# A change to a kernel

A Trainium2 kernel in Tile. Each change is traced through the code before it is run; then its result is given, and at the end why.

## The inputs

From the reference program:

~~~python
D_MODEL = 1024
BATCH = 1
SEQ = 512
DEPTH = 1
PLE_DIM = 256
NORM_EPS = 1e-6
DA_HEADS = 4
DA_HEAD_DIM = 64
DA_V_DIM = 2 * DA_HEAD_DIM
DA_QK = DA_HEADS * 2 * DA_HEAD_DIM
DA_WIDTH = DA_HEADS * DA_V_DIM
DA_IN_WIDTH = 2 * DA_QK + DA_WIDTH
ROPE_THETA = 500000.0
ROT_DIM = DA_HEAD_DIM // 4
Q_BLOCK = 128
RW_HEAD = 64
RW_WIDTH = D_MODEL - DA_WIDTH
RW_HEADS = RW_WIDTH // RW_HEAD
DECAY_LORA = 64
AAA_LORA = 64
GATE_LORA = 128
RW_IN_WIDTH = 3 * RW_WIDTH + DECAY_LORA + AAA_LORA + GATE_LORA
RW_GN_EPS = 64e-5
IN_WIDTH = DA_IN_WIDTH + RW_IN_WIDTH
PEER_HEADS = 8
N_KEYS = 128
N_EXPERTS = N_KEYS * N_KEYS
PEER_TOPK = 16
PEER_QDIM = 256
PEER_HALF = PEER_QDIM // 2
TOKEN_BLOCK = 128
kernel_name = "hymba_diffattn_rwkv7_peer_block"
~~~

The reference program's inputs, by name, type and shape:

~~~text
x: float32 [1, 512, 1024]
p: float32 [1, 1, 512, 256]
positions: int32 [1, 512]
norm_mix_g: float32 [1, 1024]
w_in: float32 [1, 1024, 3328]
lam_q1: float32 [1, 64]
lam_k1: float32 [1, 64]
lam_q2: float32 [1, 64]
lam_k2: float32 [1, 64]
da_subln_g: float32 [1, 128]
rw_mu: float32 [1, 1792]
rw_w0: float32 [1, 512]
rw_w_up: float32 [1, 64, 512]
rw_a0: float32 [1, 512]
rw_a_up: float32 [1, 64, 512]
rw_g_up: float32 [1, 128, 512]
rw_k_k: float32 [1, 512]
rw_k_a: float32 [1, 512]
rw_r_k: float32 [1, 8, 64]
rw_ln_g: float32 [1, 512]
rw_ln_b: float32 [1, 512]
w_out: float32 [1, 1024, 1024]
norm_ffn_g: float32 [1, 1024]
peer_w_q: float32 [1, 1024, 2048]
peer_sub_keys: float32 [1, 8, 2, 128, 128]
peer_u: float32 [1, 16384, 1024]
peer_v: float32 [1, 16384, 1024]
norm_ple_g: float32 [1, 1024]
ple_gate_w: float32 [1, 1024, 1024]
ple_proj_w: float32 [1, 256, 1024]
norm_final_g: float32 [1024]
~~~

## The kernel

This version passes the check below. Parts that the changes do not touch are left out, as marked.

~~~python
import math
from contextlib import ExitStack
import numpy as np
import concourse.bass as bass
import concourse.tile as tile
from concourse import mybir
F32 = mybir.dt.float32
F32R = mybir.dt.float32r
F16 = mybir.dt.float16
I32 = mybir.dt.int32
U32 = mybir.dt.uint32
AF = mybir.ActivationFunctionType
OP = mybir.AluOpType
AX = mybir.AxisListType
PSUM = bass.MemoryType.PSUM
T = 512
D = 1024
NB = 4
KC = 8
RW0 = 1536
LORA0 = 3072
NEG = -3.0e38
EPS = 1e-6
# ... lines 24 to 36 stand in the diff
        self.dbg = dbg or {}
        self.flip = 0
    def debug(self, name, src, dst=None):
        if name in self.dbg:
            self.nc.sync.dma_start(self.a[name] if dst is None else dst, src)
# ... lines 42 to 50 left out
    def pool(self, ctx, name, bufs=1, **kw):
        if kw.get("space") != bass.MemoryType.DRAM:
            kw["reuse_waits"] = "tile"
        return ctx.enter_context(self.tc.tile_pool(name=name, bufs=bufs, **kw))
    def load_bcast(self, pool, name, n, **kw):
        t = pool.tile([128, n], F32, name="b_" + name, **kw)
        self.nc.sync.dma_start(t, bcast_row(self.a[name], n))
        return t
    def rsqrt(self, pool, x, cols, name):
        nc = self.nc
        half = pool.tile([128, cols], F32, name=name + "h")
# ... lines 62 to 67 left out
        for _ in range(3):
# ... lines 69 to 76 left out
    def behind(self, i, first):
        self.tc.add_manual_dep(i.ins, first.ins.name, mybir.DependencyInfo(
# ... lines 79 to 85 left out
    def split_later(self, hi, lo, src, eng=None, g=None):
        nc = self.nc
        eng = eng or nc.vector
# ... lines 89 to 98 left out
    def split(self, *args, **kw):
        self.split_later(*args, **kw)()
    def transpose_split(self, psum, xn, hi, lo, t0=0, k_to=0, tag="tp"):
        nc = self.nc
        nk = xn.shape[1] // 128
        for k0 in range(0, nk, 4):
            kn = min(4, nk - k0)
            ps = psum.tile([128, 4, 128], F32, name="tps", tag=tag)
            for k in range(kn):
                nc.tensor.transpose(ps[:, k, :], xn[:, (k0 + k) * 128:(k0 + k + 1) * 128], self.ident)
            d = slice(k_to + k0, k_to + k0 + kn)
            self.split(hi[:, d, t0:t0 + 128], lo[:, d, t0:t0 + 128], ps[:, :kn, :])
    def fetch(self, src, pattern=None):
        raw = self.wp.tile([128, D], F32, name="wraw", tag="raw", bufs=3)
        n = 1
        for x in src.shape[1:]:
            n *= x
        self.nc.sync.dma_start(raw[:, :n] if len(src.shape) == 2 else
                               raw[:, :n].rearrange("p (k n) -> p k n", k=src.shape[1]), src)
        return raw[:, :n]
    def halves_of(self, n):
        whi = self.wp.tile([128, D], F32R, name="whi", tag="hi", bufs=2)
        wlo = self.wp.tile([128, D], F32R, name="wlo", tag="lo", bufs=2)
        return whi[:, :n], wlo[:, :n]
    def halves(self, raw, eng=None):
        whi, wlo = self.halves_of(raw.shape[1])
        self.split(whi, wlo, raw, eng)
        return whi, wlo
    def stream(self, w, c0, n, nk=KC, eng=None, g=None):
        for k in range(0, nk, 2):
            raw = self.fetch(w[k * 128:(k + 2) * 128, c0:c0 + n].rearrange("(k p) n -> p k n", k=2))
            if g is None:
                hi, lo = self.halves(raw, eng)
            else:
                hi, lo = self.halves_of(raw.shape[1])
            for j in range(2):
                s = slice(j * n, (j + 1) * n)
# ... lines 136 to 142 stand in the diff
            if midway and k == nk // 2:
                midway()
            for b in range(NB):
                s = slice(b * 128, b * 128 + 128)
                o = accs[b][:, :n]
# ... lines 148 to 155 stand in the diff
            raw = self.fetch(w[k * 128:(k + 1) * 128, :])
            if k < 2:
                hi, lo = self.halves_of(raw.shape[1])
            else:
                hi = pool.tile([128, D], F32R, name=f"rhi{k}")
                lo = pool.tile([128, D], F32R, name=f"rlo{k}")
            self.split(hi, lo, raw, eng[k % len(eng)] if eng else None, None if g is None else g[:, k:k + 1])
            out.append((hi, lo))
        return out
    def proj_block(self, psum, hi, lo, w, consume, bufs=4):
        for e in range(2):
            self.proj_parts(psum, [(hi, lo, e)], w, [lambda ps: consume(e, ps)], bufs)
    def proj_parts(self, psum, parts, w, consumers, bufs=4):
        nc = self.nc
        outs = [psum.tile([128, 512], F32, name="accr", tag="acc", bufs=bufs) for _ in parts]
        for k, (whi, wlo) in enumerate(w):
            for o, (hi, lo, e) in zip(outs, parts):
                d = slice(512 * e, 512 * e + 512)
                hk, lk = (x[k // 4][:, k % 4] if isinstance(x, list) else x[:, k] for x in (hi, lo))
                nc.tensor.matmul(o, hk, whi[:, d], start=(k == 0), stop=False)
                nc.tensor.matmul(o, hk, wlo[:, d], start=False, stop=False)
                nc.tensor.matmul(o, lk, whi[:, d], start=False, stop=(k == len(w) - 1))
        for o, consume in zip(outs, consumers):
            consume(o)
# ... lines 180 to 247 left out
    def rope_tables(self, pool, tmp):
# ... lines 249 to 262 left out
        def f(name):
            return tmp.tile([128, n], F32, name=name)
        def parts(v, bits, k=3):
# ... lines 266 to 291 left out
        for step, nme in ((2.0 ** 20, "h2"), (2.0 ** 9, "h1")):
            h = high(x0, step, nme)
            c = parts(math.remainder(step, 2 * math.pi), 12)
            y = f(nme + "y")
            nc.vector.tensor_scalar(y, h, c[0] / step, None, op0=OP.mult)
            reduce(y, nme)
            for cc in c[1:]:
                nc.vector.scalar_tensor_tensor(y, h, cc / step, y, op0=OP.mult, op1=OP.add)
# ... lines 300 to 309 left out
        w = f("xw")
        nc.vector.tensor_scalar(x0, x0, math.pi / 2, None, op0=OP.add)
        nc.vector.tensor_scalar(w, x0, math.pi, -2 * math.pi, op0=OP.is_gt, op1=OP.mult)
        nc.vector.tensor_add(x0, x0, w)
# ... lines 314 to 322 stand in the diff
        zt = {}
        mu = self.p2("mu")
        nc.sync.dma_start(mu[:, :n], bcast_row(self.a["rw_mu"][:, g0:g0 + n], n))
        def consume(b, ps):
            z = self.p2("z")
            zt[b] = z
            nc.scalar.activation(z[:, :n], ps, AF.Copy, scale=rs[:, b:b + 1])
            zp = self.p2("zp")
# ... lines 331 to 338 left out
            nc.gpsimd.tensor_tensor(o, z[:, :n], zp[:, :n], op=OP.add)
            zs[b] = o
        return zs, consume
    def rw_keys(self, k):
        nc, sm, p2 = self.nc, self.small, self.p2
        kk = p2("kk")
        self.behind(nc.vector.tensor_mul(kk, k, self.k_k), self.last_lo)
        sq = p2("ksq")
        self.behind(nc.scalar.activation(sq, kk, AF.Square), self.last_hi)
        nr = sm.tile([128, 8], F32, name="knr")
        nc.vector.tensor_reduce(nr, sq.rearrange("p (h i) -> p h i", h=8), axis=AX.X, op=OP.add)
        nr = self.rsqrt(sm, nr, 8, "knx")
        nc.vector.tensor_scalar(nr, nr, 1e12, None, op0=OP.min)
        kk3 = kk.rearrange("p (h i) -> p h i", h=8)
        nc.vector.tensor_tensor(kk3, kk3, nr[:, :, None].to_broadcast([128, 8, 64]), op=OP.mult)
        return kk
    def rw_prepare(self, b, psum, r, k, v, kk, lx, st):
# ... lines 356 to 361 stand in the diff
        nc.tensor.transpose(pt[0:64, 0, :], lx[:, 0:64], ident)
        nc.tensor.transpose(pt[0:64, 1, :], lx[:, 64:128], ident)
        nc.tensor.transpose(pt[:, 2, :], lx[:, 128:256], ident)
# ... lines 365 to 367 left out
        st["lg"] = sm.tile([128, 128], F32, name="lg", bufs=NB)
        nc.vector.tensor_copy(st["lg"], pt[:, 2, :])
        p1 = psum.tile([128, 512], F32, name="plw", tag="mm")
        nc.tensor.matmul(p1, lw[:, 0, :], self.w_up, start=True, stop=True)
        sw = p2("sw")
        nc.scalar.activation(sw, p1, AF.Sigmoid)
        pa = psum.tile([128, 512], F32, name="pla", tag="mm")
        nc.tensor.matmul(pa, lw[:, 1, :], self.a_up, start=True, stop=True)
        aa = p2("aa")
        nc.scalar.activation(aa, pa, AF.Sigmoid)
        pc = psum.tile([128, 512], F32, name="pcum", tag="mm")
        nc.tensor.matmul(pc, self.tri_le, sw, start=True, stop=True)
        e_in, e_inv, e_ex, e_end = p2("e_in"), p2("e_inv"), p2("e_ex"), p2("e_end")
        nc.vector.scalar_tensor_tensor(e_ex, sw, EXPH, pc, op0=OP.mult, op1=OP.add)
# ... lines 382 to 384 left out
        pr = psum.tile([128, 512], F32, name="prem", tag="mm")
        nc.tensor.matmul(pr, self.tri_gt, sw, start=True, stop=True)
        nc.scalar.activation(e_end, pr, AF.Exp)
        pp = psum.tile([128, 4, 4], F32, name="ppc", tag="tp")
        for m in range(4):
            nc.tensor.matmul(pp[:, m, :], sw[:, m * 128:(m + 1) * 128], self.chunk_ind, start=True, stop=True)
        st["pc"] = sm.tile([128, 4, 4], F32, name="pcc", bufs=NB)
        nc.scalar.activation(st["pc"], pp, AF.Exp)
        yield
        ka = p2("ka")
        nc.vector.scalar_tensor_tensor(ka, aa, 1.0, self.k_a, op0=OP.subtract, op1=OP.mult)
        k2 = k
        nc.vector.scalar_tensor_tensor(k2, ka, 1.0, k, op0=OP.add, op1=OP.mult)
        bon = p2("bon")
        nc.gpsimd.tensor_tensor(bon, r, k2, op=OP.mult)
        nc.gpsimd.tensor_tensor(bon, bon, self.r_k, op=OP.mult)
        st["bonus"] = sm.tile([128, 8], F32, name="bonus", bufs=NB)
        nc.vector.tensor_reduce(st["bonus"], bon.rearrange("p (h i) -> p h i", h=8), axis=AX.X, op=OP.add)
# ... lines 403 to 405 left out
        nc.vector.tensor_mul(rt, r, e_in)
        nc.vector.tensor_mul(aa, aa, kk)
        yield
# ... lines 409 to 416 stand in the diff
        yield
        art = p4("art", [128, 4, 2, 128])
        bet, ktt = p2("beT"), p2("ktT")
        st["rtT"] = p2("rtT", [128, 4, 128])
        for src, dst in ((be, bet), (al, art[:, :, 0, :]), (rt, art[:, :, 1, :]), (kt, ktt)):
# ... lines 422 to 424 left out
            if dst is bet or dst is ktt:
                nc.scalar.activation(dst, pt.rearrange("p m t -> p (m t)"), AF.Copy)
            else:
                nc.scalar.activation(dst, pt, AF.Copy)
                if src is rt:
                    nc.vector.tensor_copy(st["rtT"], pt)
        yield
        aab, aak, ark = (p4(x, [128, 8, 128]) for x in ("aab", "aak", "ark"))
        st["arb"] = p4("arb", [128, 8, 128])
        for lhs, d0, d1 in ((bet, aab, st["arb"]), (ktt, aak, ark)):
            for m2 in range(2):
                for s in range(2):
# ... lines 437 to 442 left out
                    h = slice(4 * m2 + s, 4 * m2 + s + 3, 2)
                    nc.vector.tensor_tensor(d0[:, h, :], ps[:, :, 0, :],
                                            self.mask2[:, None, 0, :].to_broadcast([128, 2, 128]), op=OP.mult)
                    nc.vector.tensor_tensor(d1[:, h, :], ps[:, :, 1, :],
                                            self.mask2[:, None, 1, :].to_broadcast([128, 2, 128]), op=OP.mult)
            yield
            if lhs is bet:
                for c in range(4):
                    q = slice(32 * c, 32 * c + 32)
                    ad = self.ad[b // 2]
                    dst = bass.AP(tensor=ad.tensor, offset=ad.offset + (b % 2 * 32 + c * 8) * 1024,
                                  ap=[[32, 32], [1024, 8], [1, 32]])
                    nc.sync.dma_start(dst, aab[q, :, 32 * c:32 * c + 32])
        for x, dram in ((aak, self.d_xg[b][:, 512:1024]), (ark, self.d_yk[b])):
            pg = psum.tile([128, 8, 64], F32, name="pg", tag="mm")
            for h in range(8):
                nc.tensor.matmul(pg[:, h, :], x[:, h, :], v[:, h * 64:h * 64 + 64], start=True, stop=True)
            g = p2("akv")
            nc.scalar.activation(g, pg.rearrange("p h v -> p (h v)"), AF.Copy)
            nc.sync.dma_start(dram, g)
# ... lines 463 to 482 stand in the diff
        nc.gpsimd.memset(tt, 0.0)
        for c in range(4):
            q = slice(32 * c, 32 * c + 32)
            td = self.td[b // 2]
            src = bass.AP(tensor=td.tensor, offset=td.offset + (b % 2 * 32 + c * 8) * 1024,
                          ap=[[32, 32], [1024, 8], [1, 32]])
# ... lines 489 to 498 stand in the diff
            for h in range(4):
                d = slice((4 * q + h) * 64, (4 * q + h) * 64 + 64)
# ... lines 501 to 506 stand in the diff
            pm = psum.tile([128, 4, 64], F32, name="pmt", tag="mm")
            for h in range(8):
                m, o = h // 2, 64 * (h % 2)
                nc.tensor.matmul(pm[o:o + 64, m, :], wu[q, 0, h, :], st["bh"][q, h * 64:h * 64 + 64],
                                 start=True, stop=True)
            nc.scalar.activation(mt[:, c, :, :], pm, AF.Copy)
        st["mt"] = mt
        pr = psum.tile([128, 4, 128], F32, name="prp", tag="mm")
        for h in range(8):
            m, o = h // 2, 64 * (h % 2)
            nc.tensor.matmul(pr[o:o + 64, m, :], wu[:, 0, h, :], st["arb"][:, h, :], start=True, stop=True)
        nc.vector.tensor_tensor(st["rtT"], pr, st["rtT"], op=OP.add)
        st["rp"] = st["rtT"]
    def rw_states(self, b, st, s_in, psum):
        nc = self.nc
        st["s"] = []
        s = s_in
        for c in range(4):
# ... lines 525 to 542 stand in the diff
            else:
                for h in range(8):
                    m, o = h // 2, 64 * (h % 2)
                    nc.tensor.matmul(ps[o:o + 64, m, :], st["mt"][o:o + 64, c, m, :], s[o:o + 64, m, :],
                                     start=False, stop=(m == 3), skip_group_check=True)
                nc.vector.tensor_tensor(new, s, st["pc"][:, :, c, None].to_broadcast([128, 4, 64]), op=OP.mult)
                nc.vector.tensor_tensor(new, ps, new, op=OP.add)
            s = new
            yield
        st["after"] = s
    def rw_out(self, b, st, psum, out):
        nc = self.nc
        sm = self.small
        p3 = psum.tile([128, 512], F32, name="plg", tag="mm")
        nc.tensor.matmul(p3, st["lg"], self.g_up, start=True, stop=True)
        g = self.p2("rwg")
        nc.scalar.activation(g, p3, AF.Copy)
        bv = self.p2("bv", [128, 8, 64])
        nc.gpsimd.tensor_tensor(bv, st["v"].rearrange("p (h v) -> p h v", h=8),
                                st["bonus"][:, :, None].to_broadcast([128, 8, 64]), op=OP.mult)
# ... lines 563 to 565 left out
        yk = st["yk"].rearrange("p (h v) -> p h v", h=8)
        for par in range(2):
            py = psum.tile([128, 4, 64], F32, name="py", tag="mm")
# ... lines 569 to 582 left out
        nc.vector.tensor_reduce(mean, y, axis=AX.X, op=OP.add)
# ... lines 584 to 588 left out
        nc.vector.tensor_reduce(var, sq, axis=AX.X, op=OP.add)
# ... lines 590 to 616 left out
    def da_block(self, b, qT, kT, vs, psum, out):
        nc = self.nc
        nk = (b + 1) * 128
        sm = self.small
        av = []
        for h in range(4):
# ... lines 623 to 636 left out
            nc.vector.scalar_tensor_tensor(p[0][:, :nk], p[1][:, :nk], st[:, 3:4], p[0][:, :nk], op0=OP.mult,
                                           op1=OP.add)
# ... lines 639 to 641 left out
            if h % 2 == 0:
                ah2 = self.p4("ah", [128, 2, 4, 128])
            ah = ah2[:, h % 2]
            nc.scalar.activation(ah[:, :b + 1, :], pt[:, :b + 1, :], AF.Copy)
            av.append(ah)
            yield
        po = psum.tile([128, 4, 128], F32, name="po", tag="acc", bufs=4)
# ... lines 649 to 653 left out
        sq = self.p2("osq", [128, 4, 128])
        nc.scalar.activation(sq, po, AF.Square)
        nc.vector.tensor_reduce(ss, sq, axis=AX.X, op=OP.add)
        r = self.rstd(sm, ss, 128, EPS, cols=4, name="ors")
# ... lines 658 to 663 stand in the diff
        with ExitStack() as ctx:
            dram = self.pool(ctx, "mx_dram", space=bass.MemoryType.DRAM)
# ... lines 666 to 673 stand in the diff
            act = self.pool(c1, "mx_act", side="right")
            hi = act.tile([128, KC, T], F32R, name="uhi")
            lo = act.tile([128, KC, T], F32R, name="ulo")
            g = cpool.tile([128, KC], F32, name="g_mix")
            nc.sync.dma_start(g, a["norm_mix_gT"])
            rs = cpool.tile([128, NB], F32, name="r_mix")
            self.pages = self.pool(ctx, "mx_pages")
            xs = []
            for b in range(NB):
                xs.append(self.p4("x"))
                nc.sync.dma_start(xs[b], a["x"][b * 128:b * 128 + 128, :])
                self.transpose_split(psum, xs[b], hi, lo, b * 128, tag="mm")
            def row_scales():
                for b in range(NB):
                    ssb = self.small.tile([128, 1], F32, name="ss")
                    self.squares(self.p4("sqs"), xs[b], ssb)
                    self.rms(rs[:, b:b + 1], ssb)
            self.mixer_consts(cpool)
            p2, p4 = self.p2, self.p4
            zs = {}
            for tag, c0, n in (("k", 512, 512), ("l", 1536, 256), ("r", 0, 512), ("v", 1024, 512)):
                z, consume = self.shift_group(rs, (lambda: self.small.tile([128, 256], F32, name="zsl", bufs=NB))
                                              if tag == "l" else (lambda: p2("zs")), c0, n)
                self.proj(psum, hi, lo, w, RW0 + c0, n, consume, g=g, midway=None if zs else row_scales)
                zs[tag] = z
                if tag == "r":
                    kks = [self.rw_keys(zs["k"][b]) for b in range(NB)]
            self.rope_tables(cpool, cpool)
            self.lambdas(cpool)
            qT, kT, vs = {}, [p4(f"kT{i}", [128, 2, T]) for i in range(2)], {}
            def eat_q(b, ps):
                z = p2("z")
                nc.scalar.activation(z, ps, AF.Copy, scale=rs[:, b:b + 1])
                qT[b] = p2("qT", [128, 4, 128])
                self.da_prepare(b, z, qT[b], psum)
            def eat_k(b, ps):
                z = p2("z")
                nc.scalar.activation(z, ps, AF.Copy, scale=rs[:, b:b + 1])
                self.da_prepare(b, z, kT, psum)
            def eat_v(b, ps):
                vs[b] = p2("dav")
# ... lines 715 to 729 stand in the diff
            post = self.pool(ctx, "mx_post", side="right")
            self.late_consts(cpool)
            def rw():
                s = None
                for b in range(NB):
                    self.rw_solved(b, sts[b], post, psum)
                    yield
                    yield from self.rw_states(b, sts[b], s, psum)
                    s = sts[b]["after"]
                    self.rw_out(b, sts[b], psum, ocat[b][:, 512:1024])
                    yield
            def da():
                for b in range(NB):
# ... lines 743 to 760 stand in the diff
        with ExitStack() as ctx:
            act = self.pool(ctx, "op_act")
# ... lines 763 to 780 stand in the diff
        nc.vector.max_index(idx[:, 0:8], vals[:, 0:8], src)
        rest = tmp.tile([128, n], F32, name=f"rest{n}", bufs=2)
        nc.vector.match_replace(rest, vals[:, 0:8], src, NEG)
        nc.vector.max(vals[:, 8:16], rest)
        nc.vector.max_index(idx[:, 8:16], vals[:, 8:16], rest)
    def retrieve(self, hi, lo, pool):
# ... lines 787 to 789 left out
        runs, n = [], 0
# ... lines 791 to 795 left out
        with ExitStack() as ctx:
            qp = self.pool(ctx, "q_t", 2)
            tmp = self.pool(ctx, "q_tmp", 2)
            sc = self.pool(ctx, "q_sc", 2, space=PSUM)
            keys = qp.tile([128, 16, 128], F32, name="keys", bufs=1)
# ... lines 801 to 807 left out
                    accs = [psum.tile([128, 512], F32, name=f"accq{j}", tag="acc") for j in range(4)]
# ... lines 809 to 845 left out
        for i, ni, nj, at in runs:
# ... lines 847 to 867 left out
    def peer(self, outer, acc0, hdram, rp, hi, lo, xn0, u2, close):
        tc, nc, a = self.tc, self.nc, self.a
        NT = T - 128
        GS = 2.0 ** 14
        GRP, TB, AHEAD, ROWS = 64, 8, 42, 4
# ... lines 873 to 875 left out
        PAGE = PR * NT
        NQ = NT // TB
        flat = "p h k -> p (h k)"
        with ExitStack() as ctx:
            dram = self.pool(ctx, "pe_dram", space=bass.MemoryType.DRAM)
            wp = self.wp
            cst, slots, cp, gp = [None] * 4
            outs, weights, cs = {}, {}, {}
            ahead = [dram.tile([128, NT], F32, name=f"ahead{n}") for n in range(AHEAD)]
            def fetch(tick):
                kind, c = tick
                src = a["ple_gate_w"][c * 128:(c + 1) * 128, :] if kind == "T" else a["peer_uT"][c].rearrange("p k j -> p (k j)") if kind == "H" else \
                    a["peer_v"][c * 128:c * 128 + 128, :]
                weights[tick] = self.fetch(src)
            def halves(tick):
                kind, c = tick
                raw = weights[tick]
                weights[tick] = self.halves_of(raw.shape[1])
                if kind == "T":
                    return self.split_later(*weights[tick], raw, nc.vector, g_ple[:, c:c + 1])
                return self.split_later(*weights[tick], raw,
                                        nc.gpsimd if kind == "H" or c < AHEAD - 1 else nc.vector)
# ... lines 898 to 908 left out
                    g = rp.tile([128, D], F32, name="row", bufs=ROWS)[:, :NT]
# ... lines 910 to 943 left out
            first = gates[:, PAGE:].rearrange("p (i t) -> p i t", i=GRP)
# ... lines 945 to 961 left out
                it = rp.tile([128, D], F32, name="row", bufs=ROWS)[:, :NT].bitcast(I32)
# ... lines 963 to 1004 left out
            def combine(c, psum, among=()):
                vhi, vlo = weights.pop(("V", c))
                chi, clo = cs.pop(c)
                for b in range(NB - 1):
                    s = slice(b * 128, b * 128 + 128)
                    if c == 0:
                        for e in range(2):
                            outs[b, e] = psum.tile([128, 512], F32, name=f"po{b}{e}", tag=f"po{b}{e}")
# ... lines 1013 to 1033 left out
                    row = rp.tile([128, D], F32, name="row", bufs=ROWS)
# ... lines 1035 to 1064 left out
            with tc.manual_schedule():
# ... lines 1066 to 1075 left out
                for i in range(AHEAD, len(ticks)):
# ... lines 1077 to 1079 left out
                        r = rp.tile([128, D], F32, name="row", bufs=ROWS)
# ... lines 1081 to 1091 left out
                    else:
# ... lines 1093 to 1106 left out
                                use()
                            first_half(0, "hid")
                            first_half(1, "g")
                        combine(n, ph, ready)
# ... lines 1111 to 1132 stand in the diff
            inner.enter_context(tc.manual_schedule())
            act = self.pool(ctx, "t_act")
            tmp = self.pool(ctx, "t_tmp", 2)
            gate = a["ple_gate_w"]
            w = {0: begun[0]}
            raws = dict(enumerate(begun))
            for k in range(3, KC):
                raws[k] = act.tile([128, D], F32, name=f"graw{k}")
                nc.sync.dma_start(raws[k], gate[k * 128:(k + 1) * 128, :])
# ... lines 1142 to 1148 stand in the diff
            ss = [act.tile([128, 4], F32, name=f"ssf{b}") for b in range(NB)]
            accs = {}
            banks = iter([f"po{b}{e}" for b in (0, 1, 2, 0, 1) for e in range(2)])
            def weight(k, eng=None):
                w[k] = [act.tile([128, D], F32R, name=f"g{x}{k}") for x in ("hi", "lo")]
                self.split(*w[k], raws[k], eng, g=g[:, k:k + 1])
            def add(b):
                for e in range(2):
                    d = slice(512 * e, 512 * e + 512)
                    nc.vector.tensor_tensor(h[b][:, d], outs[b - 1, e], h[b][:, d], op=OP.add)
            def squares(b):
                ssb = tmp.tile([128, 1], F32, name="ss")
                nc.scalar.activation(tmp.tile([128, D], F32, name="sqs", bufs=1), h[b], AF.Square, accum_out=ssb)
                self.rms(rs[:, b:b + 1], ssb)
            def part(b, c0, n, ks, order):
                for k in ks:
                    if k == order[0]:
                        accs[b, c0] = psum.tile([128, 512], F32, name="accr", tag=next(banks))[:, :n]
                    o, d = accs[b, c0], slice(c0, c0 + n)
                    hk, lk = (x[k // 4][:, k % 4] if isinstance(x, list) else x[:, k] for x in hs[b])
# ... lines 1169 to 1171 left out
            def eat(b, c0, n, i):
                d = slice(c0, c0 + n)
                sg = tmp.tile([128, 512], F32, name="psg")[:, :n]
                last = nc.scalar.activation(sg, accs.pop((b, c0)), AF.Sigmoid, scale=rs[:, b:b + 1])
                if (b, c0 + n) == (NB - 1, D):
                    self.behind(nc.scalar.activation(tmp.tile([128, 1], F32, name="early"), self.eps, AF.Sqrt), last)
                nc.vector.tensor_mul(sg, sg, pp[b][:, d])
                nc.vector.tensor_add(h[b][:, d], h[b][:, d], sg)
                nc.scalar.activation(sg, h[b][:, d], AF.Square, accum_out=ss[b][:, i:i + 1])
# ... lines 1181 to 1201 left out
            for b in range(1, NB):
# ... lines 1203 to 1208 left out
                for k in (2 * b + 2, 2 * b + 3):
                    if k < KC:
                        weight(k, nc.gpsimd if k == KC - 1 else nc.vector)
            for k in (6, 7):
                for c0 in (0, 512):
                    part(0, c0, 512, (k,), order)
# ... lines 1215 to 1217 left out
            for i, c0 in enumerate((0, 512)):
                eat(0, c0, 512, i)
            finish(0, 2)
            for b in range(1, NB):
                cuts = ((0, 512), (512, 512)) if b < NB - 1 else ((0, 512), (512, 256), (768, 256))
                for i, (c0, n) in enumerate(cuts):
                    part(b, c0, n, order, order)
                    eat(b, c0, n, i)
                finish(b, len(cuts))
    def build(self):
        nc, a = self.nc, self.a
# ... lines 1229 to 1234 stand in the diff
                def tile(s, *args, **kw):
                    s.pool = s.pool or self.pool(octx, "ocat", side="right")
                    return s.pool.tile(*args, **kw)
            late = Late()
            mctx = ExitStack()
            mpsum = self.pool(mctx, "mx_psum", 2, space=PSUM)
            ocat = self.mixers(late, mpsum)
            hp = self.pool(ctx, "h")
            h = [hp.tile([128, D], F32, name="h0")]
# ... lines 1244 to 1246 left out
            h += [hx.tile([128, D], F32, name=f"h{b}") for b in range(1, NB)]
            ictx = ExitStack()
            inp = self.pool(ictx, "n2_in", 2)
            g = self.load_bcast(inp, "norm_ffn_g", D, bufs=1)
# ... lines 1251 to 1258 stand in the diff
                dhi = sp.tile([128, KC, T - 128], F32R, name="u2dhi")
                dlo = sp.tile([128, KC, T - 128], F32R, name="u2dlo")
                xn0 = sp.tile([128, D], F32, name="xn0")
                qctx = ExitStack()
                qp = self.pool(qctx, "u2", side="right")
                hi = qp.tile([128, KC, T], F32R, name="u2hi")
                lo = qp.tile([128, KC, T], F32R, name="u2lo")
                with ExitStack() as c3:
                    psum = self.pool(c3, "n2_ps", 2, space=PSUM)
                    for b in range(NB):
                        r = inp.tile([128, 1], F32, name="r")
                        nc.vector.tensor_add(r, ss[:, b, 0:1], ss[:, b, 1:2])
                        self.rms(r, r)
                        xn = xn0 if b == 0 else inp.tile([128, D], F32, name="xn")
# ... lines 1273 to 1279 stand in the diff
                hctx.close()
                rows = self.pool(ctx, "rows")
# ... lines 1282 to 1288 stand in the diff
    def c(x):
        return np.ascontiguousarray(x)
    o = {
        "x": c(arr("x").reshape(T, D)),
        "pT": c(arr("p").reshape(T, 256).T),
        "positions": c(arr("positions").reshape(NB, 128).T),
# ... lines 1295 to 1304 left out
        "peer_uT": c(arr("peer_u")[0].reshape(128, 128, KC, 128).transpose(0, 3, 2, 1)),
# ... lines 1306 to 1330 left out
~~~

## The check

Each version is built for the chip and then run in the instruction-level simulator with its race detector on. The run must end, and the outputs must be finite and agree with the reference within bounds. A version can fail by a data race, a semaphore race, a deadlock, NaN or inf, wrong values, a read of memory that it has not written, or a refusal by the build. The simulator fills memory that was never written with NaN and refuses most reads of bytes that still belong to an earlier tile. Tile gives a tile its slot at its first write; tiles of one tag take their slots in the order in which the code first writes them, while other ready work may be reordered; a deadlock over slots is found when the kernel is built.

## Change 1, to the kernel above

~~~diff
--- before.py
+++ after.py
@@ -24,13 +24,17 @@
 LAM_INIT = 0.8 - 0.6 * math.exp(-0.3 * 0)
 EXPH = math.exp(-0.5)
 NKEY = 128
-PREPARE = (0, "q", 1, 2, "k", 3, "v")
-PACE = (0, 0, 1, 4)
+WEAVE = (0, (1, 1, 1, 1, 1, 1, 0, 0), (1, 1, 1, 1, 1, 1, 0, 0), (1, 1, 1, 1, 1, 1, 0, 0), (1, 1, 1, 1, 1, 1, 0, 0))
+PACE = (0, 0, 4, 0)
 STEPS = 4
-DA0 = (3, (2,))
-DA1 = (1, (0,))
+DA0 = (1, (0,))
+PLE0 = (0, 1, 2, 3, 4, 5, 6, 7)
+PLE1 = (1, (0,))
+DA1 = (3, (0, 1))
 def bcast_row(ap, n):
     return bass.AP(tensor=ap.tensor, offset=ap.offset, ap=[[0, 128], [1, n]])
+def by_row(ap):
+    return bass.AP(tensor=ap.tensor, offset=ap.offset, ap=[[512, 4], [2048, 32], [1, 512]])
 class Kernel:
     def __init__(self, tc, a, dbg=None):
         self.tc, self.nc, self.a = tc, tc.nc, a
@@ -136,7 +140,10 @@
                 if g is not None:
                     self.split(hi[:, s], lo[:, s], raw[:, s], eng, g[:, k + j:k + j + 1])
                 yield k + j, hi[:, s], lo[:, s]
-    def proj(self, psum, hi, lo, w, c0, n, consume, nk=KC, eng=None, g=None, midway=None):
+    def proj(self, *args, **kw):
+        for _ in self.proj_steps(*args, **kw):
+            pass
+    def proj_steps(self, psum, hi, lo, w, c0, n, consume, nk=KC, eng=None, g=None, midway=None):
         nc = self.nc
         accs = [psum.tile([128, 512], F32, name=f"acc{b}", tag="acc", bufs=4) for b in range(NB)]
         for k, whi, wlo in self.stream(w, c0, n, nk, eng, g):
@@ -148,8 +155,11 @@
                 nc.tensor.matmul(o, hi[:, k, s], whi, start=(k == 0), stop=False)
                 nc.tensor.matmul(o, hi[:, k, s], wlo, start=False, stop=False)
                 nc.tensor.matmul(o, lo[:, k, s], whi, start=False, stop=(k == nk - 1))
+            if k < nk - 1:
+                yield
         for b in range(NB):
             consume(b, accs[b][:, :n])
+        yield
     def resident(self, pool, w, ks, eng=None, g=None):
         out = []
         for k in ks:
@@ -314,9 +324,9 @@
         nc.vector.tensor_scalar(x0, x0, lim, -lim, op0=OP.min, op1=OP.max)
         nc.scalar.activation(self.cos.rearrange("p b j -> p (b j)"), x0, AF.Sin)
     def p2(self, name, shape=(128, 512), dt=F32):
-        return self.pages.tile(list(shape), dt, name=name, tag="p2", bufs=32)
+        return self.pages.tile(list(shape), dt, name=name, tag="p2", bufs=28)
     def p4(self, name, shape=(128, 1024), dt=F32):
-        return self.pages.tile(list(shape), dt, name=name, tag="p4", bufs=12)
+        return self.pages.tile(list(shape), dt, name=name, tag="p4", bufs=14)
     def shift_group(self, rs, alloc, g0, n):
         nc = self.nc
         zs = {}
@@ -356,6 +366,7 @@
         nc = self.nc
         ident, sm, p2, p4 = self.ident, self.small, self.p2, self.p4
         st["v"] = v
+        nc.sync.dma_start(by_row(self.d_v[b]), v)
         nc.scalar.activation(lx[:, 0:64], lx[:, 0:64], AF.Tanh)
         nc.scalar.activation(lx[:, 128:256], lx[:, 128:256], AF.Sigmoid)
         pt = psum.tile([128, 3, 128], F32, name="ptl", tag="tp")
@@ -409,8 +420,8 @@
         bh, kh = p2("bh"), p2("kh")
         nc.gpsimd.tensor_tensor(bh, aa, e_end, op=OP.mult)
         nc.gpsimd.tensor_tensor(kh, k2, e_end, op=OP.mult)
-        nc.sync.dma_start(self.d_bh[b], bh)
-        nc.sync.dma_start(self.d_kh[b], kh)
+        nc.sync.dma_start(by_row(self.d_bh[b]), bh)
+        nc.sync.dma_start(by_row(self.d_kh[b]), kh)
         be, kt = aa, k2
         nc.vector.tensor_mul(be, aa, e_inv)
         nc.vector.tensor_mul(kt, k2, e_inv)
@@ -463,20 +474,25 @@
             yield
     def rw_solve(self, half):
         nc = self.nc
-        if half == 0:
-            self.sol = [self.p4(x, [128, 32, 32]) for x in ("sol_u", "sol_x", "sol_p")]
-        q = slice(64 * half, 64 * half + 64)
-        u, x, pr = (y[q] for y in self.sol)
-        nc.sync.dma_start(u.rearrange("p s t -> p (s t)"), self.ad[half])
+        u = self.p4("sol_u", [128, 32, 32])
+        x, pr = (self.p2(y, [128, 16, 32]) for y in ("sol_x", "sol_p"))
+        uf, xf = (y.rearrange("p s t -> p (s t)") for y in (u, x))
         nc.gpsimd.memset(x, 0.0)
-        xf = x.rearrange("p s t -> p (s t)")
-        nc.gpsimd.memset(xf[:, 0:1024:33], 1.0)
+        for par in range(2):
+            q = slice(64 * par, 64 * par + 64)
+            nc.sync.dma_start(uf[q], self.ad[half])
+            nc.gpsimd.memset(xf[q, par:512:34], 1.0)
+        nc.gpsimd.memset(uf[:, 0:1024:33], 1.0)
         for t in range(1, 32):
-            nc.vector.tensor_tensor(pr[:, :t, :t], x[:, :t, :t],
-                                    u[:, None, :t, t].to_broadcast([64, t, t]), op=OP.mult)
-            nc.vector.tensor_reduce(x[:, :t, t], pr[:, :t, :t], axis=AX.X, op=OP.add)
+            n, m = (t + 1) // 2, t + 1
+            nc.vector.tensor_tensor(pr[:, :n, :m], x[:, :n, :m], u[:, None, :m, t].to_broadcast([128, n, m]),
+                                    op=OP.mult)
+            nc.vector.tensor_reduce(x[:, :n, t], pr[:, :n, :m], axis=AX.X, op=OP.add)
             yield
-        nc.sync.dma_start(self.td[half], xf)
+        td = self.td[half]
+        for par in range(2):
+            dst = bass.AP(tensor=td.tensor, offset=td.offset + 32 * par, ap=[[1024, 64], [64, 16], [1, 32]])
+            nc.sync.dma_start(dst, x[64 * par:64 * par + 64])
     def rw_solved(self, b, st, post, psum):
         nc = self.nc
         tt = self.p4("tt", [128, 8, 128])
@@ -489,10 +505,16 @@
             nc.sync.dma_start(tt[q, :, 32 * c:32 * c + 32], src)
         xg = self.p4("xg", [128, 2, 512])
         nc.sync.dma_start(xg.rearrange("p x c -> p (x c)"), self.d_xg[b])
-        st["bh"], st["kh"], st["yk"] = self.p2("bhr"), self.p2("khr"), self.p2("ykr")
-        nc.sync.dma_start(st["bh"], self.d_bh[b])
-        nc.sync.dma_start(st["kh"], self.d_kh[b])
+        st["bh"], st["yk"] = self.p2("bhr"), self.p2("ykr")
+        nc.sync.dma_start(st["bh"], by_row(self.d_bh[b]))
         nc.sync.dma_start(st["yk"], self.d_yk[b])
+        st["bk"], st["uv"] = self.p4("bk", [128, 4, 4, 64]), self.p4("uv", [128, 4, 4, 64])
+        for par in range(2):
+            o = 64 * par
+            for dst, x in ((st["bk"][o:o + 32], self.d_bh[b]), (st["bk"][o + 32:o + 64], self.d_kh[b]),
+                           (st["uv"][o + 32:o + 64], self.d_v[b])):
+                nc.sync.dma_start(dst.rearrange("p c m i -> p (c m) i"), bass.AP(tensor=x.tensor, offset=x.offset + o,
+                                                                                 ap=[[2048, 32], [128, 16], [1, 64]]))
         wu = post.tile([128, 2, 8, 64], F32, name="wu", bufs=2)
         for q in range(2):
             ps = psum.tile([128, 4, 2, 64], F32, name="pwu", tag="mm")
@@ -501,6 +523,9 @@
                 nc.tensor.matmul(ps[:, h, :, :], tt[:, 4 * q + h, :], xg[:, :, d], start=True, stop=True)
             nc.scalar.activation(wu[:, :, 4 * q:4 * q + 4, :], ps.rearrange("p h x v -> p x h v"), AF.Copy)
         st["wu"] = wu
+        for c in range(4):
+            for par in range(2):
+                nc.sync.dma_start(st["uv"][64 * par:64 * par + 32, c], wu[32 * c:32 * c + 32, 1, par::2, :])
         mt = self.p4("mt", [128, 4, 4, 64])
         for c in range(4):
             q = slice(32 * c, 32 * c + 32)
@@ -525,18 +550,12 @@
             st["s"].append(s)
             if b == NB - 1 and c == 3:
                 break
-            q = slice(32 * c, 32 * c + 32)
             ps = psum.tile([128, 4, 64], F32, name="pst", tag="tp")
             last = s is None
             for h in range(8):
                 m, o = h // 2, 64 * (h % 2)
-                nc.tensor.matmul(ps[o:o + 64, m, :], st["bh"][q, h * 64:h * 64 + 64], st["wu"][q, 1, h, :],
-                                 start=(m == 0), stop=False, skip_group_check=True)
-            for h in range(8):
-                m, o = h // 2, 64 * (h % 2)
-                nc.tensor.matmul(ps[o:o + 64, m, :], st["kh"][q, h * 64:h * 64 + 64],
-                                 st["v"][q, h * 64:h * 64 + 64],
-                                 start=False, stop=last and m == 3, skip_group_check=True)
+                nc.tensor.matmul(ps[o:o + 64, m, :], st["bk"][o:o + 64, c, m, :], st["uv"][o:o + 64, c, m, :],
+                                 start=(m == 0), stop=last and m == 3, skip_group_check=True)
             new = self.p2("state", [128, 4, 64])
             if s is None:
                 nc.vector.tensor_copy(new, ps)
@@ -658,6 +677,22 @@
         for h in range(4):
             nc.vector.scalar_tensor_tensor(out[:, h * 128:h * 128 + 128], po[:, h, :], r[:, h:h + 1], self.subln,
                                            op0=OP.mult, op1=OP.mult)
+    def ple_proj(self, psum):
+        a = self.a
+        w = [self.halves(self.fetch(a["ple_proj_w"][k * 128:(k + 1) * 128, :]), self.nc.gpsimd) for k in range(2)]
+        hi, lo = (self.p4(f"p{x}", [128, 2, T], F32R) for x in ("hi", "lo"))
+        raw = self.fetch(a["pT"].rearrange("(k p) t -> p k t", k=2))
+        self.split(*(x.rearrange("p k t -> p (k t)") for x in (hi, lo)), raw, self.nc.gpsimd)
+        yield
+        for b in range(NB):
+            s = slice(b * 128, b * 128 + 128)
+            for e in range(2):
+                def eat(ps):
+                    o = self.p2("pp")
+                    self.nc.scalar.activation(o, ps, AF.Copy)
+                    self.nc.sync.dma_start(self.pd[b][:, 512 * e:512 * e + 512], o)
+                self.proj_parts(psum, [(hi[:, :, s], lo[:, :, s], e)], w, [eat])
+                yield
     def mixers(self, ocat_pool, psum):
         tc, nc, a = self.tc, self.nc, self.a
         w = a["w_in"]
@@ -666,8 +701,8 @@
             self.ad = [dram.tile([64, 1024], F32, name=f"ad{i}") for i in range(2)]
             self.td = [dram.tile([64, 1024], F32, name=f"td{i}") for i in range(2)]
             self.d_xg = [dram.tile([128, 1024], F32, name=f"d_xg{b}") for b in range(NB)]
-            self.d_bh, self.d_kh, self.d_yk = ([dram.tile([128, 512], F32, name=f"d_{x}{b}") for b in range(NB)]
-                                               for x in ("bh", "kh", "yk"))
+            self.d_bh, self.d_kh, self.d_v, self.d_yk = ([dram.tile([128, 512], F32, name=f"d_{x}{b}") for b in range(NB)]
+                                               for x in ("bh", "kh", "v", "yk"))
             cpool = self.pool(ctx, "mx_const")
             self.small = self.pool(ctx, "mx_small", 2)
             c1 = ExitStack()
@@ -715,15 +750,21 @@
                 nc.scalar.activation(vs[b], ps, AF.Copy, scale=rs[:, b:b + 1])
             sts = [{} for b in range(NB)]
             solve = self.rw_solve(0)
-            for step in PREPARE:
-                if isinstance(step, int):
-                    b = step
-                    for _ in self.rw_prepare(b, psum, zs["r"][b], zs["k"][b], zs["v"][b], kks[b], zs["l"][b], sts[b]):
-                        for _ in range(PACE[b]):
-                            next(solve, None)
-                else:
-                    i = "qkv".index(step)
-                    self.proj(psum, hi, lo, w, 512 * i, 512, (eat_q, eat_k, eat_v)[i], g=g)
+            def projections():
+                for i, eat in enumerate((eat_q, eat_k, eat_v)):
+                    yield from self.proj_steps(psum, hi, lo, w, 512 * i, 512, eat, g=g)
+            ahead = projections()
+            for _ in range(WEAVE[0]):
+                next(ahead, None)
+            for b in range(NB):
+                for i, _ in enumerate(self.rw_prepare(b, psum, zs["r"][b], zs["k"][b], zs["v"][b], kks[b], zs["l"][b],
+                                                      sts[b])):
+                    for _ in range(PACE[b]):
+                        next(solve, None)
+                    for _ in range(WEAVE[1 + b][i % len(WEAVE[1 + b])]):
+                        next(ahead, None)
+            for _ in ahead:
+                pass
             c1.close()
             ocat = [ocat_pool.tile([128, D], F32, name=f"ocat{b}") for b in range(NB)]
             ocat_pool.first = [ocat_pool.tile([128, KC, 128], F32R, name=f"o{x}0") for x in ("hi", "lo")]
@@ -743,18 +784,23 @@
                     yield from self.da_block(b, qT[b], kT, vs, psum, ocat[b][:, 0:512])
             for _ in solve:
                 pass
-            solve, rw, da = self.rw_solve(1), rw(), da()
+            solve, rw, da, ple = self.rw_solve(1), rw(), da(), self.ple_proj(psum)
             for i in range(-(-31 // STEPS)):
+                if i in PLE0:
+                    next(ple, None)
                 for _ in range(STEPS):
                     next(solve, None)
                 next(rw, None)
                 if i % DA0[0] in DA0[1]:
                     next(da, None)
             for i, _ in enumerate(rw):
+                if i % PLE1[0] in PLE1[1]:
+                    next(ple, None)
                 if i % DA1[0] in DA1[1]:
                     next(da, None)
-            for _ in da:
-                pass
+            for x in (da, ple):
+                for _ in x:
+                    pass
             return ocat
     def out_proj(self, ocat, first, h, ss, psum):
         nc, a = self.nc, self.a
@@ -763,18 +809,23 @@
             w = self.resident(act, a["w_out"], range(2), (nc.vector, nc.gpsimd))
             for b in range(NB):
                 nc.sync.dma_start(h[b], a["x"][b * 128:b * 128 + 128, :])
+            T_of, eats = {}, {}
             for b in range(NB):
-                hi, lo = first if b == 0 else (act.tile([128, KC, 128], F32R, name=f"o{x}{b}") for x in ("hi", "lo"))
-                self.transpose_split(psum, ocat[b][:, 0:512], hi, lo, tag="mm")
-                self.transpose_split(psum, ocat[b][:, 512:1024], hi, lo, k_to=4, tag="mm")
-                if b == 0:
+                T_of[b] = first if b == 0 else [act.tile([128, KC, 128], F32R, name=f"o{x}{b}") for x in ("hi", "lo")]
+                self.transpose_split(psum, ocat[b][:, 0:512], *T_of[b], tag="mm")
+                self.transpose_split(psum, ocat[b][:, 512:1024], *T_of[b], k_to=4, tag="mm")
+                if b == 1:
                     w += self.resident(act, a["w_out"], range(2, KC), (nc.vector, nc.gpsimd))
-                def eat(e, ps):
+                def eat(b, e, ps):
                     d = slice(512 * e, 512 * e + 512)
                     nc.vector.tensor_tensor(h[b][:, d], ps, h[b][:, d], op=OP.add)
                     scr = act.tile([128, 512], F32, name="sqo", bufs=2)
                     nc.scalar.activation(scr, h[b][:, d], AF.Square, accum_out=ss[:, b, e:e + 1])
-                self.proj_block(psum, hi, lo, w, eat)
+                if b:
+                    parts = [(x, e) for x in ((0, 1) if b == 1 else (b,)) for e in range(2)]
+                    for ps in ([parts] if b == 1 else [[p] for p in parts]):
+                        self.proj_parts(psum, [(*T_of[x], e) for x, e in ps], w,
+                                        [lambda acc, x=x, e=e: eat(x, e, acc) for x, e in ps])
     def top16(self, tmp, src, n, vals, idx):
         nc = self.nc
         nc.vector.max(vals[:, 0:8], src)
@@ -1111,22 +1162,7 @@
                         if n < AHEAD - 1 and n % 2 and n > 1:
                             use()
         return ph, [acc0] + res, outs, [list(x) for x in zip(*first_T)], g_ple, [weights["T", k] for k in range(3)]
-    def ple_proj(self, tmp, psum, pd):
-        nc, a = self.nc, self.a
-        phi = tmp.tile([128, 2, T], F32R, name="phi", bufs=1)
-        plo = tmp.tile([128, 2, T], F32R, name="plo", bufs=1)
-        pr = tmp.tile([128, 2, T], F32, name="praw", bufs=1)
-        nc.sync.dma_start(pr, a["pT"].rearrange("(k p) t -> p k t", k=2))
-        self.split(phi, plo, pr, nc.gpsimd)
-        w = [self.halves(self.fetch(a["ple_proj_w"][k * 128:(k + 1) * 128, :]), nc.gpsimd) for k in range(2)]
-        for b in range(NB):
-            pp = tmp.tile([128, D], F32, name="pp")
-            def eat(e, ps):
-                nc.scalar.activation(pp[:, 512 * e:512 * e + 512], ps, AF.Copy)
-            s = slice(b * 128, b * 128 + 128)
-            self.proj_block(psum, phi[:, :, s], plo[:, :, s], w, eat, bufs=2)
-            nc.sync.dma_start(pd[b], pp)
-    def tail(self, psum, h, outs, first, g, begun, pd):
+    def tail(self, psum, h, outs, first, g, begun):
         tc, nc, a = self.tc, self.nc, self.a
         with ExitStack() as ctx:
             inner = ExitStack()
@@ -1142,7 +1178,7 @@
             gf = self.load_bcast(act, "norm_final_g", D)
             pp = [act.tile([128, D], F32, name=f"pp{b}") for b in range(NB)]
             for b in range(NB):
-                nc.sync.dma_start(pp[b], pd[b])
+                nc.sync.dma_start(pp[b], self.pd[b])
             rs = act.tile([128, NB], F32, name="r_ple")
             hs = [first] + [[act.tile([128, KC, 128], F32R, name=f"t{x}{b}") for x in ("hi", "lo")]
                             for b in range(1, NB)]
@@ -1229,6 +1265,8 @@
         with ExitStack() as ctx:
             base = self.pool(ctx, "base")
             self.setup(base, self.pool(ctx, "weights"))
+            dram = self.pool(ctx, "dram", space=bass.MemoryType.DRAM)
+            self.pd = [dram.tile([128, D], F32, name=f"pd{b}") for b in range(NB)]
             octx = ExitStack()
             class Late:
                 pool = None
@@ -1251,8 +1289,6 @@
             self.out_proj(ocat, late.first, h, ss, mpsum)
             mctx.close()
             octx.close()
-            dram = self.pool(ctx, "pd_dram", space=bass.MemoryType.DRAM)
-            pd = [dram.tile([128, D], F32, name=f"pd{b}") for b in range(NB)]
             hd = [dram.tile([128, D], F32, name=f"hd{b}") for b in range(1, NB)]
             with ExitStack() as c2:
                 sp = self.pool(c2, "ffn", side="right")
@@ -1273,7 +1309,6 @@
                         for d in (slice(0, 512), slice(512, D)):
                             nc.vector.scalar_tensor_tensor(xn[:, d], h[b][:, d], r, g[:, d], op0=OP.mult, op1=OP.mult)
                         self.transpose_split(psum, xn, hi, lo, b * 128)
-                    self.ple_proj(inp, psum, pd)
                 for b in range(1, NB):
                     nc.sync.dma_start(hd[b - 1], h[b])
                 ictx.close()
@@ -1282,7 +1317,7 @@
                 for src, dst in ((hi, dhi), (lo, dlo)):
                     nc.sync.dma_start(dst.bitcast(F32), src[:, :, 128:].bitcast(F32))
                 left = self.peer(ctx, h[0], hd, rows, dhi, dlo, xn0, (hi, lo, sp), qctx.close)
-            self.tail(*left, pd)
+            self.tail(*left)
 def lay_out(inputs):
     def arr(n):
         return np.ascontiguousarray(np.asarray(inputs[n]))
~~~

### Trace

1. The hunks, in order.
 - Constants: `WEAVE`, `PACE`, `DA0`, `PLE0`, `PLE1`, `DA1`, and a DRAM view `by_row`.
 - `proj` becomes a wrapper around the generator `proj_steps` (PSUM tag "acc", bufs 4).
 - Tag "p2" goes from 32 to 28 bufs and "p4" from 12 to 14.
 - `rw_prepare` stores `v`, `bh` and `kh` through `by_row`.
 - `rw_solve` uses 128 partitions, with rows split by parity.
 - `rw_solved` adds "bk" and "uv"; `khr` goes.
 - `rw_states` has one K=64 matmul per head.
 - `ple_proj` becomes a generator inside `mixers`, writing `self.pd`.
 - `out_proj` handles blocks 0 and 1 together.
 - `tail` and `build` follow the new `pd`.

2. Pool size. Before: 32·2048 + 12·4096 = 114688 bytes per partition. After: 28·2048 + 14·4096 = 114688. The pages pool does not grow. The `inp` pool loses phi, plo, praw and pp.

3. Generator counts. `proj_steps` yields after k = 0..6 and once after the consumers, so 8 per projection and 24 in all. `rw_prepare` yields 8 times (three early ones, one after the transposes, two for the grams, two for aak/ark). `WEAVE` advances on six of them: 4·6 = 24. q is consumed in block 1 at its second yield, k in block 2 at its fourth, v in block 3 at its sixth. The printed part of `rw_prepare` takes only "tp" and "mm" banks, so four open "acc" tiles do not block it. `proj` still drains the generator, `midway` included. Closed.

4. When does solve 0 run relative to its data? `PACE` is 4 for b=2, so 8·4 = 32 advances: 31 yields plus the final stores. `self.ad[0]` is filled by blocks 0 and 1 earlier. Solve 1 gets `STEPS`·8 = 32 advances in i = 0..7. `rw` takes six advances per block, so `rw_solved(2)` is advance 13, after solve 1. Its `td[1]` is written before it is read.

5. Solver arithmetic. Row i = 2n+par sits at partition half par, index n. The ones go to `xf[q, par:512:34]`: par 0 gives 0, 34 .. 510, par 1 gives 1 .. 511, sixteen each, which is column 2n+par. `uf[:, 0:1024:33]` sets the 32 diagonal elements to 1.
 t=1: n=1, m=2. Row 0 gets x00·u01 + 0·1; row 1 gets 0·u01 + 1·1 = 1. Correct.
 t=2: n=1, m=3. Rows 0 and 1 are updated; row 2 keeps its preset 1.
 t=31: n=16, m=32. Row 31 gets its own 1 back.
 Elements of `u` below the diagonal are never read, and `pr[:, :n, :m]` is written before it is reduced. Both inputs of the multiply are SBUF from partition 0.
 The store puts (n, t) at 32·par + 64n + t = 32·(2n+par) + t, the old layout. Closed.

6. Does the diagonal memset race with the DMA into `u`? The DMAs into `uf[q]` come first in code and the memset overlaps them in the same tile, so a write-after-write dependency is tracked. The gpsimd clears and ones of `x` touch each core's own partitions. Closed.

7. `by_row` sends partition 32c+s to offset 512c + 2048s. The "bk" read starts at 64·par with steps 2048, 128, 1; index 4c+m gives 512c+128m, so it reads time 32c+s, head 2m+par. Partitions o..o+32 hold bh and o+32..o+64 hold kh. "uv" holds `wu[.., 1, par::2, :]` and v in the same places. Each partition and each c of both tiles is written before `rw_states`.
 The SBUF side steps partitions only in dim 0, as the Trainium skill's DMA page demands.
 Could a `[4, 32, 512]` view against a `[128, 512]` tile be refused? Element counts and order agree, but the dimension lists differ, while other transfers printed here match theirs. No printed line settles this, so it stays a residual doubt.

8. State matmul. K=64 sums 32 terms bh·wu1 and 32 terms kh·v, which equals the two old K=32 products. Start flags fall on h=0 (quadrants 0-1) and h=1 (quadrants 2-3). The PSUM page says a first write clears the bank's bits only on the quadrants it writes, so m = 1..3 overwrite and the following `mt` products accumulate. The two row tiles write different quadrants, whereas the collision measured there between row tiles needs one bank and one quadrant. With `s` None, `stop=last and m == 3` marks the last products of the group. Closed.

9. Can tag "p4" run out? After preparation: kT 2, arb 4 (kept, assuming `rw_out` reads them). At i=0: phi and plo 2, sol_u 1, making 9. `rw_solved(0)` adds tt, xg, bk, uv: 13. tt and xg end at the "pwu" matmuls, then mt: 12. `da` adds ah at i=0 (13) and the second ah at i=2 (14). At i=4, chunk 3 ends bk, uv and mt before `po` frees the ah pair and block 1 starts. At i=5 `rw_out` ends arb0. At i=6: kT 2, arb 3, sol_u, phi, plo, one ah = 9, plus tt, xg, bk, uv = 13. For the tiles counted here the peak equals 14, and 14 slots exist.

10. Tag "p2". Before preparation: 12 shifted tiles and 4 kk, 16. Block 0 peaks near 23. In block 2: 16 held with qT, seven temporaries and sol_x/sol_p give 25. After preparation v, rtT, qT and dav hold 16; with sol 2, yk 1 and four states it is 23, plus the attention temporary `osq`. Only one head is in progress between yields, and five slots remain. No cycle shows.

11. `ple_proj` keeps two "hi" and two "lo" weight tiles, exactly their bufs. All `w_in` streaming is drained before its first advance and `w_out` starts after it finishes, so nobody competes. It fetches three raws with three slots. pT gives 2·512 = 1024 columns, the raw width. Each of the eight advances after the first opens and consumes its "acc" tile, so `po` is not blocked. All eight halves of `self.pd` are stored before `tail` loads them. `eat` is called at once, so its b and e are current. `hd` finds `dram`, now opened earlier.

12. `out_proj`: at b=1 the weights reach eight, then four parts take four "acc" tiles and each is consumed. Blocks 2 and 3 take one tile at a time. The lambdas bind x and e by default. The "mm" transposes use other banks. `peer` returns six values and `tail` takes six after self.

13. Weighing: no certain fault emerges. Ranked doubts are the `by_row` dimension mismatch, then the tight "p4" count with unseen lines. The riskiest new access is the "uv"/"bk" gather. It is closed by `ap=[[2048, 32], [128, 16], [1, 64]]` matching `by_row` and by the `wu` copies over all c and par. The forecast is a pass.

Verdict before the run: it passes the check (chance of passing: 82 in 100).

### Result

The version passed the check.

## Why change 1 passed

A near version failed with a data race:

~~~text
PsumBankConflict: PSUM bank conflict (core 0): PE WRITE(pst_2575) and the earlier PE WRITE(pst_2575) both use PSUM bank 7, partitions 0-31, and nothing orders them: the earlier instruction is PE instruction #1062 and engine PE is only synchronized with PE instructions through #1053. PSUM collision: two Tensor Engine matmuls from different row tiles (stationary operands at SBUF partitions 64 and 0, tiling mode 64x64) write the same PSUM bank quadrant (partitions 0-63 and 0-63) without ordering. The PE array runs different row tiles of one tiling mode concurrently; on trn2 this is NRT error 1004 (PSUM_COLLISION) at 4 or more fp32 columns per matmul and silently wrong sums at 1-2 columns.
[cut]
~~~

From that version to this one (the hunks that bear on the fault; 3 others are left out):

~~~diff
--- before.py
+++ after.py
@@ -365,4 +367,5 @@
         ident, sm, p2, p4 = self.ident, self.small, self.p2, self.p4
         st["v"] = v
+        nc.sync.dma_start(by_row(self.d_v[b]), v)
         nc.scalar.activation(lx[:, 0:64], lx[:, 0:64], AF.Tanh)
         nc.scalar.activation(lx[:, 128:256], lx[:, 128:256], AF.Sigmoid)
@@ -418,6 +421,6 @@
         nc.gpsimd.tensor_tensor(bh, aa, e_end, op=OP.mult)
         nc.gpsimd.tensor_tensor(kh, k2, e_end, op=OP.mult)
-        nc.sync.dma_start(self.d_bh[b], bh)
-        nc.sync.dma_start(self.d_kh[b], kh)
+        nc.sync.dma_start(by_row(self.d_bh[b]), bh)
+        nc.sync.dma_start(by_row(self.d_kh[b]), kh)
         be, kt = aa, k2
         nc.vector.tensor_mul(be, aa, e_inv)
@@ -504,15 +507,13 @@
         nc.sync.dma_start(xg.rearrange("p x c -> p (x c)"), self.d_xg[b])
         st["bh"], st["yk"] = self.p2("bhr"), self.p2("ykr")
-        nc.sync.dma_start(st["bh"], self.d_bh[b])
+        nc.sync.dma_start(st["bh"], by_row(self.d_bh[b]))
         nc.sync.dma_start(st["yk"], self.d_yk[b])
-        st["bk"], st["uv"] = self.p4("bk", [128, 2, 512]), self.p4("uv", [128, 2, 512])
-        for o in range(2):
-            for i, x in enumerate((self.d_bh[b], self.d_kh[b])):
-                nc.sync.dma_start(st["bk"][64 * o + 32 * i:64 * o + 32 * i + 32],
-                                  bass.AP(tensor=x.tensor, offset=x.offset + o * 32 * 512,
-                                          ap=[[512, 32], [64 * 512, 2], [1, 512]]))
-        for c in range(4):
-            o = 64 * (c % 2) + 32
-            nc.sync.dma_start(st["uv"][o:o + 32, c // 2], st["v"][32 * c:32 * c + 32])
+        st["bk"], st["uv"] = self.p4("bk", [128, 4, 4, 64]), self.p4("uv", [128, 4, 4, 64])
+        for par in range(2):
+            o = 64 * par
+            for dst, x in ((st["bk"][o:o + 32], self.d_bh[b]), (st["bk"][o + 32:o + 64], self.d_kh[b]),
+                           (st["uv"][o + 32:o + 64], self.d_v[b])):
+                nc.sync.dma_start(dst.rearrange("p c m i -> p (c m) i"), bass.AP(tensor=x.tensor, offset=x.offset + o,
+                                                                                 ap=[[2048, 32], [128, 16], [1, 64]]))
         wu = post.tile([128, 2, 8, 64], F32, name="wu", bufs=2)
         for q in range(2):
@@ -524,6 +525,6 @@
         st["wu"] = wu
         for c in range(4):
-            o = 64 * (c % 2)
-            nc.sync.dma_start(st["uv"][o:o + 32, c // 2], wu[32 * c:32 * c + 32, 1].rearrange("p h v -> p (h v)"))
+            for par in range(2):
+                nc.sync.dma_start(st["uv"][64 * par:64 * par + 32, c], wu[32 * c:32 * c + 32, 1, par::2, :])
         mt = self.p4("mt", [128, 4, 4, 64])
         for c in range(4):
@@ -550,10 +551,9 @@
             if b == NB - 1 and c == 3:
                 break
-            q = slice(64 * (c % 2), 64 * (c % 2) + 64)
             ps = psum.tile([128, 4, 64], F32, name="pst", tag="tp")
             last = s is None
             for h in range(8):
-                m, o, d = h // 2, 64 * (h % 2), slice(h * 64, h * 64 + 64)
-                nc.tensor.matmul(ps[o:o + 64, m, :], st["bk"][q, c // 2, d], st["uv"][q, c // 2, d],
+                m, o = h // 2, 64 * (h % 2)
+                nc.tensor.matmul(ps[o:o + 64, m, :], st["bk"][o:o + 64, c, m, :], st["uv"][o:o + 64, c, m, :],
                                  start=(m == 0), stop=last and m == 3, skip_group_check=True)
             new = self.p2("state", [128, 4, 64])
~~~

The easiest place to break is the PSUM tile `pst` in `rw_states`, which takes the chunk product and then the `mt` product.

In the near version the first used `q = slice(64 * (c % 2), 64 * (c % 2) + 64)`. For odd c the stationary operand started at partition 64 while h even wrote `ps[0:64]`. The following `st["mt"][o:o + 64, c, m, :]` product with o=0 wrote the same partitions from row tile 0. The message names exactly this: rows "64 and 0", mode 64x64, both writing 0-63, unordered. It gives ids, not source lines, but both writes are to one `pst` tile: there only a chunk product with odd c writes 0-63 from row 64, and then only the `mt` product writes 0-63 from row 0.

Now `st["bk"][o:o + 64, c, m, :]` ties the row tile to the output half. Both products from row tile 0 write 0-63, and both from 64 write 64-127. The rule comes from the message and from the PSUM page: different row tiles of one tiling mode must not write one bank and quadrant unordered.

The parity layout supports this: `by_row` makes time 32c+s land at 2048s+512c, and the gather reads head 2m+par for each half. The original kernel's K=32 products did start at 32c, against 64-row `mt` products; a different tiling mode is the likely protection there.

The trace in hindsight. The forecast was right. Step 8 decided it: "The two row tiles write different quadrants". It did not spell out that the `mt` products share row tile o.

Step 4 is false in "six advances per block": block 3 breaks at c=3, so it takes 1+3+1 = 5. Nothing depends on it.

Step 6 is false in "touch each core's own partitions". Pool cores count from the operand's start, so for par=1 core 0 writes partitions 64-79, which core 4 cleared. It takes a wait or an explicit drain to make that safe; the pass proves nothing for the chip.

The result settles step 7's shape doubt and shows that the 14 slots of step 9 suffice for this build; it does not confirm that the peak is exactly 14. Steps 9 and 10 rested partly on left-out lines; step 10's counts were estimates.

To carry over. When matmuls of one tiling mode accumulate into one PSUM tile, list the stationary operand's start partition beside the output partitions for every product, and check that each bank quadrant is written from one row tile only.
